# A change to a kernel

A Trainium2 kernel in Tile. Each change is traced through the code before it is run; then its result is given, and at the end why.

## The inputs

From the reference program:

~~~python
D_MODEL = 2048
BATCH = 1
SEQ = 256
DEPTH = 1
N_META = 16
BLOCK = 128
LEAD_PAD = BLOCK - N_META
WINDOW = 128
ATT_HEADS = 16
ATT_KV_HEADS = 4
ATT_HEAD_DIM = 64
ATT_GROUP = ATT_HEADS // ATT_KV_HEADS
REL_BUCKETS = 32
REL_MAX_DIST = 128
RET_HEADS = 8
RET_QK_DIM = 128
RET_V_DIM = 256
D_ATT = ATT_HEADS * ATT_HEAD_DIM
D_KV = ATT_KV_HEADS * ATT_HEAD_DIM
D_RQK = RET_HEADS * RET_QK_DIM
D_RV = RET_HEADS * RET_V_DIM
D_FF = -(-8 * D_MODEL // (3 * 256)) * 256
IN_SPLITS = [D_ATT, D_KV, D_KV, D_RQK, D_RQK, D_RV, D_RV, D_MODEL, D_MODEL]
D_IN = sum(IN_SPLITS)
IN_OFFSETS = [int(o) for o in np.cumsum(IN_SPLITS)[:-1]]
NORM_EPS = 1e-5
NEG = -1e30
kernel_name = "hybrid_swa_sink_retention_gated_block"
_drawn_inputs = setup_inputs
def setup_inputs(seed: int = 0) -> dict:
    key = jax.random.key(seed)
    ks = jax.random.split(key, 13)
    f32 = jnp.float32
    nrm = lambda k, shape, s: jax.random.normal(k, shape, f32) * s
    return {
        "x": nrm(ks[0], (BATCH, SEQ, D_MODEL), 1.0),
        "meta_tokens": nrm(ks[1], (N_META, D_MODEL), 1.0),
        "rel_bias": nrm(ks[2], (REL_BUCKETS, ATT_HEADS), 0.5),
        "norm1": 1.0 + nrm(ks[3], (DEPTH, D_MODEL), 0.02),
        "w_in": nrm(ks[4], (DEPTH, D_MODEL, D_IN), D_MODEL ** -0.5),
        "attn_sinks": nrm(ks[5], (DEPTH, ATT_HEADS), 1.0),
        "w_attn_br": nrm(ks[6], (DEPTH, D_ATT, D_MODEL), D_ATT ** -0.5),
        "w_ret_br": nrm(ks[7], (DEPTH, D_RV, D_MODEL), D_RV ** -0.5),
        "w_out": nrm(ks[8], (DEPTH, D_MODEL, D_MODEL), D_MODEL ** -0.5),
        "norm2": 1.0 + nrm(ks[9], (DEPTH, D_MODEL), 0.02),
        "w_gate_up": nrm(ks[10], (DEPTH, D_MODEL, 2 * D_FF), D_MODEL ** -0.5),
        "w_down": nrm(ks[11], (DEPTH, D_FF, D_MODEL), D_FF ** -0.5),
        "norm_f": 1.0 + nrm(ks[12], (D_MODEL,), 0.02),
    }
def setup_inputs(seed=0):
    import zlib
    import numpy as np
    out = dict(_drawn_inputs(seed))
    spreads = {}
    factors = {'norm1': 4.002, 'attn_sinks': 64.0, 'norm2': 3.941, 'norm_f': 8.434}
    for name, (base, spread) in spreads.items():
        noise = np.random.default_rng([zlib.crc32(name.encode()), seed]).standard_normal(out[name].shape)
        drawn = base * np.exp(spread * noise) if base else spread * noise
        out[name] = __import__('jax').numpy.asarray(drawn.astype(out[name].dtype))
    for name, factor in factors.items():
        out[name] = (out[name] * factor).astype(out[name].dtype)
    return out
~~~

## The kernel

This version passes the check below. Parts that the changes do not touch are left out, as marked.

~~~python
from collections import deque
from contextlib import ExitStack
import concourse.bass as bass
import concourse.tile as tile
from concourse import mybir
from concourse._compat import with_exitstack
from concourse.masks import make_identity
F32 = mybir.dt.float32
F32R = mybir.dt.float32r
BF16 = mybir.dt.bfloat16
AF = mybir.ActivationFunctionType
ALU = mybir.AluOpType
D = 2048
S = 256
NM = 16
T = NM + S
KD = D // 128
D_FF = 5632
KF = D_FF // 128
# ... lines 20 to 24 left out
class Group:
    def __init__(self, w, cols, kt, kind, rhs, evac, n=S, split=False, before=None, after=None):
        self.w, self.cols, self.kt, self.kind, self.rhs, self.evac = w, cols, kt, kind, rhs, evac
        self.n, self.split, self.before, self.after = n, split, before, after
        self.raw = {}
        self.parts = {}
        self.ps = [None, None]
@with_exitstack
def hybrid_block_kernel(ctx: ExitStack, tc: tile.TileContext, x, meta, rel_bias, norm1, w_in, sinks,
# ... lines 34 to 39 left out
    def open_pool(name, bufs, side="left", space=None):
        st = ExitStack()
        kw = {"space": space} if space is not None else {"side": side}
        return st, st.enter_context(tc.tile_pool(name=name, bufs=bufs, **kw))
    const = ctx.enter_context(tc.tile_pool(name="const", bufs=1))
    wraw = ctx.enter_context(tc.tile_pool(name="wraw", bufs=3))
    wsp = ctx.enter_context(tc.tile_pool(name="wsp", bufs=4))
    ev = ctx.enter_context(tc.tile_pool(name="ev", bufs=2))
    dram = ctx.enter_context(tc.tile_pool(name="dram", bufs=1, space=bass.MemoryType.DRAM))
    psm = ctx.enter_context(tc.tile_pool(name="psm", bufs=3, space=bass.MemoryType.PSUM))
    psa = ctx.enter_context(tc.tile_pool(name="psa", bufs=2, space=bass.MemoryType.PSUM))
    def aux():
        return psa.tile([128, 512], F32, name="aux")
    mm = nc.tensor.matmul
    ident = const.tile([128, 128], F32, name="ident")
    make_identity(nc, ident)
    ones = const.tile([128, 128], F32, name="ones")
# ... lines 57 to 62 stand in the diff
    r1 = const.tile([128, T], F32, name="r1")
    r8 = const.tile([128, S], F32, name="r8")
    def twice(t):
        return t.unsqueeze(1).broadcast_to([128, 2, t.shape[-1]])
    ss1 = const.tile([128, 3, 4], F32, name="ss1")
    ms1 = const.tile([128, 4], F32, name="ms1")
    def load(g, c):
# ... lines 70 to 76 stand in the diff
            nc.sync.dma_start(out=raw[:, :, 256:512], in_=rows[:, :, c1:c1 + 256])
        g.raw[c] = raw
    def split(g, c, half):
        raw = g.raw[c]
        if g.kind == "w":
            src, shape = raw[:, :, half * 256:(half + 1) * 256], [128, 4, 256]
        else:
            src, shape = raw[:, 2 * half:2 * half + 2, :], [128, 2, 512]
        hi = wsp.tile(shape, F32R, name="hi")
        lo = wsp.tile(shape, F32R, name="lo")
# ... lines 87 to 94 stand in the diff
                g.ps[half] = psm.tile([128, 2, 512], F32, name="ps")
            ps = g.ps[half]
            for k in range(4):
                kt = 4 * c + k
                first, last = kt == 0, kt == nk - 1
                xhi, xlo, xhl = g.rhs(kt)
                for ct in range(2):
                    wh, wl = hi[:, k, ct * 128:(ct + 1) * 128], lo[:, k, ct * 128:(ct + 1) * 128]
                    if g.split:
                        full = ps[:, ct, :].rearrange("p (a n) -> p a n", a=2)
                        if last:
                            mm(out=ps[:, ct, 0:S], lhsT=wl, rhs=xhi, start=False, stop=False)
                            mm(out=full, lhsT=wh, rhs=xhl, start=False, stop=True)
                        else:
                            mm(out=full, lhsT=wh, rhs=xhl, start=first, stop=False)
                            mm(out=ps[:, ct, 0:S], lhsT=wl, rhs=xhi, start=False, stop=False)
                    else:
                        o = ps[:, ct, 0:g.n]
                        mm(out=o, lhsT=wh, rhs=xlo, start=first, stop=False)
                        mm(out=o, lhsT=wl, rhs=xhi, start=False, stop=False)
                        mm(out=o, lhsT=wh, rhs=xhi, start=False, stop=last)
        else:
            if c == 0 and half == 0:
                g.ps[0] = psm.tile([128, 2, 512], F32, name="ps")
            ps = g.ps[0]
# ... lines 120 to 126 stand in the diff
                    mm(out=o, lhsT=xhi[:, tok], rhs=lo[:, k, :], start=False, stop=False)
                    mm(out=o, lhsT=xhi[:, tok], rhs=hi[:, k, :], start=False, stop=kt == nk - 1)
    side = deque()
    def pump(n):
        while n > 0 and side:
            try:
                next(side[0])
                n -= 1
            except StopIteration:
                side.popleft()
    def drain():
        while side:
            pump(1)
    xn_st, xnp = open_pool("xn", 1)
    xn = xnp.tile([128, KD, 2, T], F32R, name="xn")
    a_st, a_pool = open_pool("a", 1, "right")
    a_hl = a_pool.tile([128, 8, 2, S], F32R, name="a_hl")
    xs_st, xs = open_pool("xs", 1, "right")
    xt = xs.tile([128, 2, D], F32, name="xt")
    mt = xs.tile([NM, D], F32, name="mt")
    g_sb = xs.tile([16, 2, 128], F32, name="g_sb")
    hot = xs.tile([32, NREL], F32, name="hot")
    rb = xs.tile([32, 16], F32, name="rb")
    tb = xs.tile([16, NREL], F32, name="tb")
# ... lines 151 to 161 stand in the diff
        nc.tensor.transpose(out=p[:, 0:16], in_=g_sb[:, i, :], identity=ident[0:16, 0:16])
        nc.vector.tensor_copy(out=dst, in_=p[:, 0:16])
    def split_t(p, dst, gain):
        nc.scalar.activation(out=dst[:, 0, :], in_=p, func=AF.Copy, scale=gain)
        nc.vector.scalar_tensor_tensor(out=dst[:, 1, :], in0=p, scalar=gain, in1=dst[:, 0, :].bitcast(F32),
                                       op0=ALU.mult, op1=ALU.subtract)
    sq = xs.tile([128, 512], F32, name="sq")
    def norm_chunk(q):
        if q == 0:
            gains(0, gain1)
        for k in range(4):
            kt = 4 * q + k
            sl = slice(kt * 128, (kt + 1) * 128)
            p = aux()
            nc.tensor.transpose(out=p[:, 0:NM], in_=mt[:, sl], identity=ident[0:NM, 0:NM])
            for t in range(2):
                nc.tensor.transpose(out=p[:, NM + 128 * t:NM + 128 * (t + 1)], in_=xt[:, t, sl], identity=ident)
            split_t(p[:, 0:T], xn[:, kt], gain1[:, kt:kt + 1])
    def squares(q):
        sl = slice(q * 512, (q + 1) * 512)
        for t in range(2):
            nc.scalar.activation(out=sq, in_=xt[:, t, sl], func=AF.Square, accum_out=ss1[:, t, q:q + 1])
        nc.scalar.activation(out=sq[0:NM], in_=mt[:, sl], func=AF.Square, accum_out=ss1[0:NM, 2, q:q + 1])
    def bcast_rstd(pieces, dst):
        p = aux()
        end = 0
        for col, np_, o in pieces:
            dg = ev.tile([128, 128], F32, name="dg")
            nc.vector.tensor_scalar(out=dg[0:np_, 0:np_], in0=ident[0:np_, 0:np_], scalar1=col, scalar2=None,
                                    op0=ALU.mult)
            mm(out=p[:, o:o + np_], lhsT=ones[0:np_, :], rhs=dg[0:np_, 0:np_], start=True, stop=True)
            end = max(end, o + np_)
        nc.vector.tensor_copy(out=dst, in_=p[:, 0:end])
    def rstd(dst, ssq, n, width):
        nc.vector.tensor_scalar(out=dst, in0=ssq, scalar1=1.0 / n, scalar2=EPS, op0=ALU.mult, op1=ALU.add)
        nc.gpsimd.tensor_tensor(out=dst, in0=dst, in1=mhalf[0:dst.shape[0], 0:width], op=ALU.pow)
    def norm_end():
        nc.vector.tensor_reduce(out=ms1[:, 0:2], in_=ss1[:, 0:2, :], axis=mybir.AxisListType.X, op=ALU.add)
        nc.vector.tensor_reduce(out=ms1[0:NM, 2:3], in_=ss1[0:NM, 2:3, :], axis=mybir.AxisListType.X, op=ALU.add)
        rstd(ms1[:, 0:2], ms1[:, 0:2], D, 2)
        rstd(ms1[0:NM, 2:3], ms1[0:NM, 2:3], D, 1)
        bcast_rstd([(ms1[0:NM, 2:3], NM, 0), (ms1[:, 0:1], 128, NM), (ms1[:, 1:2], 128, NM + 128)], r1)
        nc.vector.tensor_scalar(out=r8, in0=r1[:, NM:T], scalar1=0.125, scalar2=None, op0=ALU.mult)
        gains(1, gain2)
    c_state = {}
    def bias_table():
        nc.gpsimd.dma_start(out=hot, in_=c_hot)
        nc.gpsimd.dma_start(out=rb, in_=rel_bias)
        nc.gpsimd.dma_start(out=sink, in_=sinks[0].partition_broadcast(128))
        nc.gpsimd.dma_start(out=rot, in_=c_rot)
        p = aux()
        mm(out=p[0:16, 0:NREL], lhsT=rb, rhs=hot, start=True, stop=True)
        nc.vector.tensor_copy(out=tb, in_=p[0:16, 0:NREL])
        nc.gpsimd.dma_start(out=tbd, in_=tb)
    def open_attention():
        st, cp = open_pool("att", 1, "right")
# ... lines 218 to 224 stand in the diff
            src = tbd[4 * g:4 * g + 4, :]
            ap = bass.AP(tensor=src.tensor, offset=src.offset, ap=[[1, 128], [NREL, 4], [1, n]])
            nc.gpsimd.dma_start(out=b[:, :, o:o + n], in_=ap)
        for lo, step, base in ((0, 1, -127), (144, 1, -127), (272, -1, 126)):
            nc.gpsimd.affine_select(out=b[:, :, lo:lo + 128], in_=b[:, :, lo:lo + 128],
                                    pattern=[[0, 4], [step, 128]], compare_op=ALU.is_ge, fill=NEG,
                                    base=base, channel_multiplier=step)
        c_state["bias", g] = b
    def evac_akv(i, ps):
        t = c_state["cp"].tile([128, 2, T], F32, name="kv_raw")
        nc.vector.tensor_tensor(out=t[:, :, ::-1], in0=ps[:, :, 0:T], in1=twice(r1), op=ALU.mult)
        if i == 0:
            kv = c_state["kk"].rearrange("p (c h) t -> p c h t", h=2)
            nc.scalar.copy(out=kv[0:64, :, 0, :], in_=t[0:64])
            nc.vector.tensor_copy(out=kv[64:128, :, 0, :], in_=t[0:64])
            nc.scalar.copy(out=kv[64:128, :, 1, :], in_=t[64:128])
            nc.vector.tensor_copy(out=kv[0:64, :, 1, :], in_=t[64:128])
        else:
            p = aux()
            for b in range(2):
                for c in range(2):
                    nc.tensor.transpose(out=p[:, b * 256 + c * 128:b * 256 + (c + 1) * 128],
                                        in_=t[:, c, 128 * b:128 * (b + 1)], identity=ident)
# ... lines 248 to 255 stand in the diff
        load_bias(2 * i + 1)
    def evac_aq(gi):
        def f(i, ps):
            nc.vector.tensor_tensor(out=c_state["q", gi][:, 2 * i:2 * i + 2, :], in0=ps[:, :, 0:S],
                                    in1=twice(r8), op=ALU.mult)
        return f
    BLK = ((0, 0, 144, 128), (1, 144, T, 0))
    def attention(g):
        cp, kk, v, vm = c_state["cp"], c_state["kk"], c_state["v"], c_state["vm"]
        q, bias = c_state["q", g // 2], c_state["bias", g]
        a_sb = cp.tile([128, 2, S], F32, name="a_sb", bufs=1)
# ... lines 267 to 272 stand in the diff
                hl = (h % 8) // 2
                rows = slice(64 * (h % 2), 64 * (h % 2) + 64)
                s = aux()
# ... lines 276 to 313 stand in the diff
                else:
                    nc.vector.tensor_copy(out=pt, in_=p[:, 0:384])
                pts.append(pt)
            yield
            o_ps = aux()
# ... lines 319 to 328 stand in the diff
                        todo.append((dst, pts[jp][:, 128:256], v[:, 0, vc]))
                        todo.append((dst, pts[jp][:, 256:384], v[:, 1, vc]))
            for i, (dst, l, r) in enumerate(todo):
                mm(out=dst, lhsT=l, rhs=r, start=i == 0, stop=i == len(todo) - 1)
            nc.vector.tensor_tensor(
                out=a_sb[:, :, 128 * pr:128 * (pr + 1)].rearrange("p b (j d) -> p b j d", d=64),
                in0=o_ps[:, 0:256].rearrange("p (b j d) -> p b j d", b=2, d=64),
                in1=inv.unsqueeze(3).broadcast_to([128, 2, 2, 64]), op=ALU.mult)
            yield
        p = aux()
        for c in range(2):
            for b in range(2):
                nc.tensor.transpose(out=p[:, c * 256 + b * 128:c * 256 + (b + 1) * 128],
                                    in_=a_sb[:, b, c * 128:(c + 1) * 128], identity=ident)
        pv = p.rearrange("p (c t) -> p c t", c=2)
        hi = a_hl[:, 2 * g:2 * g + 2, 0, :]
        nc.scalar.copy(out=hi, in_=pv)
        nc.vector.tensor_tensor(out=a_hl[:, 2 * g:2 * g + 2, 1, :], in0=pv, in1=hi.bitcast(F32), op=ALU.subtract)
        yield
    r_state = {}
    def open_retention():
        r_state["sg_st"], r_state["sgp"] = open_pool("sg", 4)
        st, dp = open_pool("ret", 1)
        r_state.update(st=st, dp=dp)
        dec = dp.tile([128, 8, T], F32, name="dec")
        nc.gpsimd.dma_start(out=dec, in_=c_dec)
        r_state.update(dec=dec)
        for name, i in (("cos", 0), ("sin", 1)):
            t = dp.tile([128, T], F32, name=name)
            nc.vector.tensor_tensor(out=t, in0=rot[:, i, :], in1=r1, op=ALU.mult)
            r_state[name] = t
    def evac_rot(name, i4, off):
        n = T - off
        def before():
            r_state[name, i4] = r_state["dp"].tile([128, 4, n], F32, name=name)
        def f(i, ps):
            dst = r_state[name, i4][:, 2 * i:2 * i + 2, :]
            sh = r_state["dp"].tile([128, 2, n], F32, name="sh", bufs=2)
            nc.vector.stream_shuffle(out=sh, in_=ps[:, :, 0:n], mask=SWAP)
            nc.vector.tensor_tensor(out=dst, in0=ps[:, :, 0:n], in1=twice(r_state["cos"][:, off:T]), op=ALU.mult)
            nc.gpsimd.tensor_tensor(out=sh, in0=sh, in1=twice(r_state["sin"][:, off:T]), op=ALU.mult)
            nc.vector.tensor_tensor(out=dst, in0=dst, in1=sh, op=ALU.add)
        return before, f
    def evac_rv(gi):
        def f(i, ps):
            t = r_state["rp"].tile([128, 2, T], F32, name="vt", bufs=2)
            nc.vector.tensor_tensor(out=t, in0=ps[:, :, 0:T], in1=twice(r1), op=ALU.mult)
# ... lines 376 to 446 stand in the diff
            yield
    def summed(ps, scale=None):
        t = ev.tile([128, 2, S], F32, name="t", bufs=3)
        nc.scalar.copy(out=t, in_=ps[:, :, S:2 * S])
        nc.vector.tensor_tensor(out=t, in0=ps[:, :, 0:S], in1=t, op=ALU.add)
        if scale is not None:
            nc.vector.tensor_tensor(out=t, in0=t, in1=scale, op=ALU.mult)
        return t
    rs = twice(r1[:, NM:T])
    def evac_rg(gi):
        def f(i, ps):
            t = summed(ps, rs)
            g = r_state["sgp"].tile([128, 2, S], F32, name="sg")
            nc.scalar.activation(out=g, in_=t, func=AF.Silu)
            r_state["g", gi, i] = g
        return f
    m_state = {}
    def evac_gate(name):
        def f(i, ps):
            t = summed(ps, rs)
            g = r_state["sgp"].tile([128, 2, S], F32, name="sg")
# ... lines 468 to 470 left out
    def evac_a(i, ps):
        t = summed(ps)
        g = m_state["ga", i]
        nc.vector.tensor_tensor(out=g, in0=g, in1=t, op=ALU.mult)
    def evac_r(gi):
        def f(i, ps):
            t = summed(ps, m_state["gr", i])
            nc.vector.tensor_tensor(out=t, in0=t, in1=m_state["ga", i], op=ALU.add)
            k = 4 * gi + 2 * i
            m = m_state["m"]
            nc.scalar.copy(out=m[:, k:k + 2, 0, :], in_=t)
# ... lines 482 to 484 left out
    h_state = {}
    def evac_out(gi):
        def f(i, ps):
            h, ss, hn = h_state["h"], h_state["ss"], h_state["hn"]
            sl = slice(gi * 512, (gi + 1) * 512)
            nc.vector.tensor_tensor(out=h[:, :, sl], in0=ps, in1=h[:, :, sl], op=ALU.add)
            for q in range(2):
                p = aux()
                for k in range(2):
                    kt = 4 * gi + 2 * q + k
                    for t in range(2):
                        nc.tensor.transpose(out=p[:, k * 256 + t * 128:k * 256 + (t + 1) * 128],
                                            in_=h[:, t, kt * 128:(kt + 1) * 128], identity=ident)
                for k in range(2):
                    kt = 4 * gi + 2 * q + k
                    split_t(p[:, k * 256:(k + 1) * 256], hn[:, kt], gain2[:, kt:kt + 1])
            for t in range(2):
                j = ev.tile([128, 512], BF16, name="junk", bufs=1)
                nc.scalar.activation(out=j, in_=h[:, t, sl], func=AF.Square, accum_out=ss[:, t, gi:gi + 1])
        return f
    def norm2_end():
        ms = const.tile([128, 2], F32, name="ms2")
        nc.vector.tensor_reduce(out=ms, in_=h_state["ss"], axis=mybir.AxisListType.X, op=ALU.add)
        rstd(ms, ms, D, 2)
        bcast_rstd([(ms[:, 0:1], 128, 0), (ms[:, 1:2], 128, 128)], r8)
    def evac_gu(gi):
        def f(i, ps):
            t = summed(ps, twice(r8))
            if i == 0:
                nc.scalar.activation(out=t, in_=t, func=AF.Silu)
                h_state["g"] = t
                return
            nc.vector.tensor_tensor(out=t, in0=t, in1=h_state["g"], op=ALU.mult)
            ff = h_state["ff"]
            nc.scalar.copy(out=ff[:, 2 * gi:2 * gi + 2, 0, :], in_=t)
            nc.vector.tensor_tensor(out=ff[:, 2 * gi:2 * gi + 2, 1, :], in0=t,
                                    in1=ff[:, 2 * gi:2 * gi + 2, 0, :].bitcast(F32), op=ALU.subtract)
        return f
    def evac_down(gi):
# ... lines 524 to 536 stand in the diff
        return Group(w_in, (col, col + 256), KD, "w", xrhs(T - n), evac, n, split, before, after)
    groups = []
    groups.append(gin(AK, evac_akv, n=T, before=open_attention))
    for i in range(2):
        groups.append(gin(AQ + 512 * i, evac_aq(i), before=lambda i=i: before_aq(i),
                          after=lambda i=i: side.extend((attention(2 * i), attention(2 * i + 1)))))
    def open_rp():
        drain()
        c_state["st"].close()
        r_state["r_st"], p = open_pool("r_hl", 1, "right")
        r_state["r_hl"] = p.tile([128, 16, 2, S], F32R, name="r_hl")
        r_state["rp_st"], r_state["rp"] = open_pool("rp", 1)
    def close_rp():
        drain()
        r_state["rp_st"].close()
        r_state["st"].close()
        m_state["st"], p = open_pool("mg", 1, "right")
        m_state["m"] = p.tile([128, KD, 2, S], F32R, name="m")
    for i4 in range(2):
        for name, col, off in (("rk", RK, 0), ("rq", RQ, NM)):
            b, f = evac_rot(name, i4, off)
            groups.append(gin(col + 512 * i4, f, n=T - off, before=b))
        for gi in (2 * i4, 2 * i4 + 1):
            groups.append(gin(RG + 512 * gi, evac_rg(gi), split=True))
            groups.append(gin(RV + 512 * gi, evac_rv(gi), n=T, before=open_rp if gi == 0 else None,
                              after=lambda gi=gi: side.append(retention(gi))))
    for i in range(4):
        groups.append(gin(GA + 512 * i, evac_gate("ga"), split=True))
        groups.append(gin(GR + 512 * i, evac_gate("gr"), split=True))
        groups.append(Group(w_attn_br, (512 * i, 512 * i + 256), 8, "w", plain(a_hl), evac_a, split=True))
        groups.append(Group(w_ret_br, (512 * i, 512 * i + 256), KD, "w",
                            lambda kt: plain(r_state["r_hl"])(kt), evac_r(i), split=True,
                            before=close_rp if i == 0 else None))
    def open_h():
        r_state["sg_st"].close()
        xn_st.close()
        h_state["h_st"], p = open_pool("h", 1)
        h = h_state["h"] = p.tile([128, 2, D], F32, name="h")
        h_state["ss"] = p.tile([128, 2, 4], F32, name="ss2")
# ... lines 576 to 578 left out
        h_state["n_st"], p = open_pool("hn", 1)
        h_state["hn"] = p.tile([128, KD, 2, S], F32R, name="hn")
    for i in range(4):
        groups.append(Group(w_out, (512 * i, 512 * i + 256), KD, "x", lambda kt: plain(m_state["m"])(kt), evac_out(i),
                            before=open_h if i == 0 else None))
    def open_ff():
        norm2_end()
        m_state["st"].close()
        r_state["r_st"].close()
        a_st.close()
        h_state["ff_st"], p = open_pool("ff", 1, "right")
        h_state["ff"] = p.tile([128, KF, 2, S], F32R, name="ff")
    for i in range(22):
        groups.append(Group(w_gate_up, (256 * i, D_FF + 256 * i), KD, "w", lambda kt: plain(h_state["hn"])(kt),
                            evac_gu(i), split=True, before=open_ff if i == 0 else None))
    def before_down():
        h_state["n_st"].close()
        h_state["nf_st"], p = open_pool("nf", 1)
        nf = h_state["nf"] = p.tile([128, D], F32, name="nf")
        nc.gpsimd.dma_start(out=nf, in_=norm_f.partition_broadcast(128))
    for i in range(4):
        groups.append(Group(w_down, (512 * i, 512 * i + 256), KF, "x", lambda kt: plain(h_state["ff"])(kt),
                            evac_down(i), before=before_down if i == 0 else None))
    units = [(g, c, half) for g in groups for c in range(g.kt // 4) for half in range(2)]
    loaded = split_to = 0
    def ahead(n_load, n_split):
# ... lines 605 to 610 stand in the diff
        while split_to < min(n_split, len(units)):
# ... lines 612 to 623 stand in the diff
            groups[0].before()
# ... lines 625 to 630 stand in the diff
                g.evac(half, g.ps[half])
            elif half == 1:
                g.evac(None, g.ps[0])
# ... lines 634 to 652 stand in the diff
def _tables():
    import numpy as np
    f = np.float32
    angle = np.repeat(f(1.0) / np.power(f(10000.0), np.linspace(0.0, 1.0, 64, dtype=f)), 2).astype(f)
    theta = (np.arange(T, dtype=f)[None, :] * angle[:, None]).astype(f).astype(np.float64)
    sign = np.where(np.arange(128) % 2 == 0, -1.0, 1.0)[:, None]
    rot = np.stack([np.cos(theta), sign * np.sin(theta)], axis=1).astype(f)
    gamma = 1.0 - 2.0 ** (-5.0 - np.arange(8, dtype=np.float64))
    diff = np.arange(T)[None, None, :] - np.arange(128)[:, None, None]
    dec = np.where(diff >= 0, np.exp(np.log(gamma)[None, :, None] * np.maximum(diff, 0)), 0.0) * 128.0 ** -0.5
    n = np.maximum(np.arange(NREL) - 127, 0)
# ... lines 664 to 666 left out
    return {"rot": rot, "dec": dec.astype(f), "hot": hot}
# ... lines 668 to 670 left out
def kernel(**inputs):
    import numpy as _np
    import concourse.bacc as _bacc
    import concourse.tile as _tile
    from concourse import mybir as _mybir
    from concourse.bass_utils import run_bass_kernel_spmd as _run
    nc = _bacc.Bacc("TRN2", target_bir_lowering=False, num_devices=1)
    arrays, args = {}, []
    given = {name: _np.ascontiguousarray(inputs[name]) for name in _INS}
    given.update(_tables())
    for name, a in given.items():
        a = _np.ascontiguousarray(a)
        arrays[f"in_{name}_dram"] = a
        args.append(nc.dram_tensor(f"in_{name}_dram", a.shape, _mybir.dt.from_np(a.dtype), kind="ExternalInput").ap())
# ... lines 685 to 691 stand in the diff
    return got[0]
~~~

## The check

Each version is built for the chip and then run in the instruction-level simulator with its race detector on. The run must end, and the outputs must be finite and agree with the reference within bounds. A version can fail by a data race, a semaphore race, a deadlock, NaN or inf, wrong values, a read of memory that it has not written, or a refusal by the build. The simulator fills memory that was never written with NaN and refuses most reads of bytes that still belong to an earlier tile. Tile gives a tile its slot at its first write; tiles of one tag take their slots in the order in which the code first writes them, while other ready work may be reordered; a deadlock over slots is found when the kernel is built.

## Change 1, to the kernel above

~~~diff
--- before.py
+++ after.py
@@ -57,6 +57,9 @@
     nc.gpsimd.memset(ones, 1.0)
     mhalf = const.tile([128, 8], F32, name="mhalf")
     nc.gpsimd.memset(mhalf, -0.5)
+    warm = aux()
+    for i in range(7):
+        mm(out=warm[:, 0:128], lhsT=ones, rhs=ones, start=True, stop=True)
     gain1 = const.tile([128, KD], F32, name="gain1")
     gain2 = const.tile([128, KD], F32, name="gain2")
     sink = const.tile([128, 16], F32, name="sink")
@@ -70,7 +73,7 @@
         raw = wraw.tile([128, 4, 512], F32, name="raw")
         rows = g.w[c * 512:(c + 1) * 512, :].rearrange("(k p) n -> p k n", p=128)
         c0, c1 = g.cols
-        if c1 == c0 + 256:
+        if c1 == c0 + 256 and not (g is groups[0] and c == 0):
             nc.sync.dma_start(out=raw, in_=rows[:, :, c0:c0 + 512])
         else:
             nc.sync.dma_start(out=raw[:, :, 0:256], in_=rows[:, :, c0:c0 + 256])
@@ -87,8 +90,8 @@
         nc.scalar.copy(out=hi, in_=src)
         nc.vector.tensor_tensor(out=lo, in0=src, in1=hi.bitcast(F32), op=ALU.subtract)
         g.parts[c, half] = hi, lo
-    def multiply(g, c, half):
-        hi, lo = g.parts.pop((c, half))
+    def multiply(g, c, half, toks=(0, 1)):
+        hi, lo = g.parts[c, half]
         nk = g.kt
         if g.kind == "w":
             if c == 0:
@@ -120,7 +123,7 @@
             for k in range(2):
                 kt = 4 * c + 2 * half + k
                 xhi, xlo, _ = g.rhs(kt)
-                for t in range(2):
+                for t in toks:
                     tok = slice(t * 128, (t + 1) * 128)
                     o = ps[:, t, :]
                     mm(out=o, lhsT=xlo[:, tok], rhs=hi[:, k, :], start=kt == 0, stop=False)
@@ -151,11 +154,10 @@
     rot = xs.tile([128, 2, T], F32, name="rot")
     tbd = dram.tile([16, NREL], F32, name="tbd")
     nc.scalar.dma_start(out=g_sb[:, 0, :], in_=norm1.rearrange("o (k p) -> (o k) p", p=128))
-    for q in range(4):
+    def load_x(q):
         sl = slice(q * 512, (q + 1) * 512)
-        nc.scalar.dma_start(out=xt[:, :, sl], in_=x[:, sl].rearrange("(t p) n -> p t n", p=128))
-        if q == 0:
-            nc.scalar.dma_start(out=mt, in_=meta)
+        nc.sync.dma_start(out=xt[:, :, sl], in_=x[:, sl].rearrange("(t p) n -> p t n", p=128))
+        nc.sync.dma_start(out=mt[:, sl], in_=meta[:, sl])
     nc.scalar.dma_start(out=g_sb[:, 1, :], in_=norm2.rearrange("o (k p) -> (o k) p", p=128))
     def gains(i, dst):
         p = aux()
@@ -218,7 +220,10 @@
         c_state.update(st=st, cp=cp)
         c_state["kk"] = cp.tile([128, 4, T], F32, name="kk")
         c_state["v"] = cp.tile([128, 2, S], F32, name="v_att")
-        c_state["vm"] = cp.tile([NM, S], F32, name="vm_att")
+        c_state["vm"] = cp.tile([128, S], F32, name="vm_att")
+        c_state["pk"] = [cp.tile([128, 4, 32], F32, name=f"pk{i}") for i in range(2)]
+        for t in c_state["pk"]:
+            nc.gpsimd.memset(t, 0.0)
     def load_bias(g):
         b = c_state["cp"].tile([128, 4, 416], F32, name="bias", bufs=2)
         for o, n in ((0, 144), (144, T)):
@@ -248,8 +253,12 @@
             nc.scalar.copy(out=c_state["v"].rearrange("p b n -> p (b n)"), in_=p)
             p = aux()
             for c in range(2):
-                nc.tensor.transpose(out=p[0:NM, c * 128:(c + 1) * 128], in_=t[:, c, S:T], identity=ident)
-            nc.vector.tensor_copy(out=c_state["vm"], in_=p[0:NM, 0:S])
+                m = c_state["pk"][c]
+                nc.vector.tensor_copy(out=m[:, :, 0:NM],
+                                      in_=t[:, c, S:T].unsqueeze(1).broadcast_to([128, 4, NM]))
+                nc.tensor.transpose(out=p[:, c * 128:(c + 1) * 128], in_=m.rearrange("p a n -> p (a n)"),
+                                    identity=ident)
+            nc.vector.tensor_copy(out=c_state["vm"], in_=p[:, 0:S])
     def before_aq(i):
         c_state["q", i] = c_state["cp"].tile([128, 4, S], F32, name="qt", bufs=2)
         load_bias(2 * i)
@@ -267,6 +276,7 @@
         for pr in range(2):
             inv = cp.tile([128, 2, 2], F32, name="inv", bufs=2)
             probs = []
+            pk = c_state["pk"][pr]
             for jp in range(2):
                 jj = 2 * pr + jp
                 h = 4 * g + jj
@@ -276,38 +286,36 @@
                 for b, o, n, k0 in BLK:
                     mm(out=s[:, o:o + n], lhsT=q[rows, hl, 128 * b:128 * (b + 1)], rhs=kk[rows, g, k0:T],
                        start=True, stop=True)
-                sp = cp.tile([128, 416], F32, name="sp", bufs=2)
+                sp = cp.tile([128, 2, T], F32, name="sp", bufs=2)
                 mx = cp.tile([128, 4], F32, name="mx", bufs=4)
                 for b, o, n, _ in BLK:
-                    nc.vector.tensor_tensor_reduce(out=sp[:, o:o + n], in0=s[:, o:o + n], in1=bias[:, jj, o:o + n],
+                    nc.vector.tensor_tensor_reduce(out=sp[:, b, T - n:T], in0=s[:, o:o + n], in1=bias[:, jj, o:o + n],
                                                    scale=1.0, scalar=NEG, op0=ALU.add, op1=ALU.max,
                                                    accum_out=mx[:, b:b + 1])
                 neg = cp.tile([128, 2], F32, name="neg", bufs=4)
                 nc.vector.tensor_scalar(out=neg, in0=mx[:, 0:2], scalar1=sink[:, h:h + 1], scalar2=-1.0,
                                         op0=ALU.max, op1=ALU.mult)
-                pb = cp.tile([128, 416], F32, name="pb", bufs=3)
+                pb = cp.tile([128, 2, T], F32, name="pb", bufs=3)
                 den = cp.tile([128, 4], F32, name="den", bufs=4)
                 for b, o, n, _ in BLK:
-                    nc.scalar.activation(out=pb[:, o:o + n], in_=sp[:, o:o + n], func=AF.Exp,
+                    nc.scalar.activation(out=pb[:, b, T - n:T], in_=sp[:, b, T - n:T], func=AF.Exp,
                                          bias=neg[:, b:b + 1], accum_out=den[:, b:b + 1])
                 nc.scalar.activation(out=den[:, 2:4], in_=neg, func=AF.Exp, bias=sink[:, h:h + 1])
                 nc.vector.tensor_tensor(out=den[:, 0:2], in0=den[:, 0:2], in1=den[:, 2:4], op=ALU.add)
                 nc.vector.reciprocal(out=inv[:, :, jp], in_=den[:, 0:2])
+                nc.gpsimd.tensor_copy(out=pk[:, 2 * jp:2 * jp + 2, 0:NM], in_=pb[:, :, S:T])
                 probs.append(pb)
                 yield
-            pm = cp.tile([NM, 512], F32, name="pm", bufs=1)
+            pm = cp.tile([128, 128], F32, name="pm", bufs=2)
             p = aux()
-            for jp in range(2):
-                for b, o, n, _ in BLK:
-                    c = (2 * jp + b) * 128
-                    nc.tensor.transpose(out=p[0:NM, c:c + 128], in_=probs[jp][:, o + n - NM:o + n],
-                                        identity=ident)
-            nc.scalar.copy(out=pm, in_=p[0:NM, :])
+            nc.tensor.transpose(out=p[:, 0:128], in_=pk.rearrange("p a n -> p (a n)"), identity=ident)
+            nc.scalar.copy(out=pm, in_=p[:, 0:128])
             pts = []
             for jp in range(2):
                 p = aux()
-                for i, o in enumerate((0, 144, 272)):
-                    nc.tensor.transpose(out=p[:, 128 * i:128 * (i + 1)], in_=probs[jp][:, o:o + 128], identity=ident)
+                for i, (b, o) in enumerate(((0, 128), (1, 0), (1, 128))):
+                    nc.tensor.transpose(out=p[:, 128 * i:128 * (i + 1)], in_=probs[jp][:, b, o:o + 128],
+                                        identity=ident)
                 pt = cp.tile([128, 384], F32, name="pt", bufs=3)
                 if jp == 0:
                     nc.scalar.copy(out=pt, in_=p[:, 0:384])
@@ -319,10 +327,10 @@
             todo = []
             for b in range(2):
                 for jp in range(2):
-                    c = (2 * jp + b) * 128
+                    r = slice(32 * (2 * jp + b), 32 * (2 * jp + b) + NM)
                     dst = o_ps[:, b * 128 + jp * 64:b * 128 + jp * 64 + 64]
                     vc = slice(g * 64, g * 64 + 64)
-                    todo.append((dst, pm[:, c:c + 128], vm[:, vc]))
+                    todo.append((dst, pm[r, :], vm[r, vc]))
                     if b == 0:
                         todo.append((dst, pts[jp][:, 0:128], v[:, 1, vc]))
                     else:
@@ -376,71 +384,75 @@
             r_state["v", gi, i] = t
         return f
     def retention(gi):
-        rp, dec = r_state["rp"], r_state["dec"]
+        rp, dec, r_hl = r_state["rp"], r_state["dec"], r_state["r_hl"]
         kT, qT = r_state["rk", gi // 2], r_state["rq", gi // 2]
         h0 = 2 * gi
         l0 = h0 % 4
-        vms = rp.tile([NM, 2, 256], F32, name="vm")
+        vl = rp.tile([NM, 2, 256], F32, name="vl")
         p = aux()
         for hd in range(2):
             for c in range(2):
                 nc.tensor.transpose(out=p[0:NM, hd * 256 + c * 128:hd * 256 + (c + 1) * 128],
-                                    in_=r_state["v", gi, hd][:, c, 0:NM], identity=ident)
-        nc.scalar.copy(out=vms.rearrange("p a n -> p (a n)"), in_=p[0:NM, :])
-        sm = rp.tile([NM, 2, 256], F32, name="sm")
-        p = aux()
+                                    in_=r_state["v", gi, hd][:, c, S:T], identity=ident)
+        nc.scalar.copy(out=vl.rearrange("p a n -> p (a n)"), in_=p[0:NM, :])
+        yield
+        oT = rp.tile([128, 2, 2, S], F32, name="oT")
+        sqs = []
         for hd in range(2):
-            mm(out=p[0:NM, hd * 256:(hd + 1) * 256], lhsT=kT[:, l0 + hd, 0:NM], rhs=qT[:, l0 + hd, :],
-               start=True, stop=True)
-        nc.vector.tensor_tensor(out=sm, in0=p[0:NM, :].rearrange("p (a n) -> p a n", a=2),
-                                in1=dec[0:NM, h0:h0 + 2, NM:T], op=ALU.mult)
-        yield
-        o_sb = rp.tile([128, 4, 256], F32, name="o_sb")
-        ss = rp.tile([128, 4], F32, name="ss", bufs=2)
-        for hd in range(2):
+            h = h0 + hd
             t = r_state["v", gi, hd]
             p = aux()
             for b in range(2):
                 for c in range(2):
                     nc.tensor.transpose(out=p[:, b * 256 + c * 128:b * 256 + (c + 1) * 128],
-                                        in_=t[:, c, NM + 128 * b:NM + 128 * (b + 1)], identity=ident)
+                                        in_=t[:, c, 128 * b:128 * (b + 1)], identity=ident)
             v = rp.tile([128, 512], F32, name="v", bufs=2)
             nc.scalar.copy(out=v, in_=p)
             p = aux()
-            mm(out=p[:, 0:256], lhsT=kT[:, l0 + hd, NM:NM + 128], rhs=qT[:, l0 + hd, :], start=True, stop=True)
-            mm(out=p[:, 256:384], lhsT=kT[:, l0 + hd, NM + 128:T], rhs=qT[:, l0 + hd, 128:256], start=True, stop=True)
-            sb = rp.tile([128, 384], F32, name="sb", bufs=2)
-            nc.vector.tensor_tensor(out=sb[:, 0:256], in0=p[:, 0:256], in1=dec[:, h0 + hd, 0:256], op=ALU.mult)
-            nc.vector.tensor_tensor(out=sb[:, 256:384], in0=p[:, 256:384], in1=dec[:, h0 + hd, 0:128], op=ALU.mult)
+            k, q = kT[:, l0 + hd, :], qT[:, l0 + hd, :]
+            mm(out=p[:, 0:256], lhsT=k[:, 0:128], rhs=q, start=True, stop=True)
+            mm(out=p[:, 256:400], lhsT=k[:, 128:256], rhs=q[:, 112:S], start=True, stop=True)
+            mm(out=p[0:NM, 400:416], lhsT=k[:, 256:T], rhs=q[:, 240:S], start=True, stop=True)
+            sb = rp.tile([128, 416], F32, name="sb", bufs=2)
+            nc.vector.tensor_tensor(out=sb[:, 0:256], in0=p[:, 0:256], in1=dec[:, h, NM:T], op=ALU.mult)
+            nc.vector.tensor_tensor(out=sb[:, 256:400], in0=p[:, 256:400], in1=dec[:, h, 0:144], op=ALU.mult)
+            nc.vector.tensor_tensor(out=sb[0:NM, 400:416], in0=p[0:NM, 400:416], in1=dec[0:NM, h, 0:NM], op=ALU.mult)
             yield
             p = aux()
-            todo = [(0, sm[:, hd, 0:128], vms[:, hd, :]), (0, sb[:, 0:128], v[:, 0:256]),
-                    (1, sm[:, hd, 128:256], vms[:, hd, :]), (1, sb[:, 128:256], v[:, 0:256]),
-                    (1, sb[:, 256:384], v[:, 256:512])]
-            for i, (b, l, r) in enumerate(todo):
-                mm(out=p[:, b * 256:(b + 1) * 256], lhsT=l, rhs=r, start=i == 0, stop=i == len(todo) - 1)
-            nc.scalar.copy(out=o_sb[:, 2 * hd:2 * hd + 2, :].rearrange("p a n -> p (a n)"), in_=p)
+            pv = p.rearrange("p (c t) -> p c t", c=2)
+            for c in range(2):
+                e = slice(c * 128, (c + 1) * 128)
+                mm(out=pv[:, c, 0:S], lhsT=v[:, e], rhs=sb[:, 0:256], start=c == 0, stop=False)
+                mm(out=pv[:, c, 112:S], lhsT=v[:, 256 + c * 128:256 + (c + 1) * 128], rhs=sb[:, 256:400],
+                   start=False, stop=False)
+                mm(out=pv[:, c, 240:S], lhsT=vl[:, hd, e], rhs=sb[0:NM, 400:416], start=False, stop=c == 1)
+            sq = rp.tile([128, 2, S], F32, name="sq", bufs=2)
+            nc.scalar.copy(out=oT[:, hd], in_=pv)
+            nc.scalar.activation(out=sq, in_=pv, func=AF.Square)
+            sqs.append(sq)
             yield
+        p = aux()
+        for hd in range(2):
             for b in range(2):
-                j = ev.tile([128, 512], BF16, name="junk", bufs=1)
-                nc.scalar.activation(out=j[:, 0:256], in_=o_sb[:, 2 * hd + b, :], func=AF.Square,
-                                     accum_out=ss[:, 2 * hd + b:2 * hd + b + 1])
-        rstd(ss, ss, 256, 4)
+                for c in range(2):
+                    mm(out=p[:, 2 * hd + b:2 * hd + b + 1], lhsT=sqs[hd][:, c, b * 128:(b + 1) * 128],
+                       rhs=ones[:, 0:1], start=hd + b + c == 0, stop=hd + b + c == 3)
+        ss = rp.tile([128, 4], F32, name="ss", bufs=2)
+        rstd(ss, p[:, 0:4], 256, 4)
+        dg = rp.tile([128, 4, 128], F32, name="dg")
         for i in range(4):
-            nc.vector.tensor_scalar(out=o_sb[:, i, :], in0=o_sb[:, i, :], scalar1=ss[:, i:i + 1], scalar2=None,
-                                    op0=ALU.mult)
+            nc.vector.tensor_scalar(out=dg[:, i, :], in0=ident, scalar1=ss[:, i:i + 1], scalar2=None, op0=ALU.mult)
         yield
-        r_hl = r_state["r_hl"]
+        p = aux()
+        mm(out=p, lhsT=ones, rhs=dg.rearrange("p a n -> p (a n)"), start=True, stop=True)
         for hd in range(2):
-            p = aux()
-            for c in range(2):
-                for b in range(2):
-                    nc.tensor.transpose(out=p[:, c * 256 + b * 128:c * 256 + (b + 1) * 128],
-                                        in_=o_sb[:, 2 * hd + b, c * 128:(c + 1) * 128], identity=ident)
-            rf = rp.tile([128, 2, S], F32, name="rf")
-            nc.vector.tensor_tensor(out=rf, in0=p.rearrange("p (c t) -> p c t", c=2), in1=r_state["g", gi, hd],
-                                    op=ALU.mult)
+            g = r_state["g", gi, hd]
+            nc.vector.tensor_tensor(out=g, in0=twice(p[:, 256 * hd:256 * (hd + 1)]), in1=g, op=ALU.mult)
+        yield
+        for hd in range(2):
             k = 4 * gi + 2 * hd
+            rf = oT[:, hd]
+            nc.vector.tensor_tensor(out=rf, in0=rf, in1=r_state["g", gi, hd], op=ALU.mult)
             nc.scalar.copy(out=r_hl[:, k:k + 2, 0, :], in_=rf)
             nc.vector.tensor_tensor(out=r_hl[:, k:k + 2, 1, :], in0=rf, in1=r_hl[:, k:k + 2, 0, :].bitcast(F32),
                                     op=ALU.subtract)
@@ -524,13 +536,26 @@
         def f(i, ps):
             h, ss, nf = h_state["h"], h_state["ss"], h_state["nf"]
             sl = slice(gi * 512, (gi + 1) * 512)
-            nc.vector.tensor_tensor(out=h[:, :, sl], in0=ps, in1=h[:, :, sl], op=ALU.add)
-            for t in range(2):
+            for t in ((0, 1) if i is None else (i,)):
+                nc.vector.tensor_tensor(out=h[:, t, sl], in0=ps[:, t, :], in1=h[:, t, sl], op=ALU.add)
                 j = ev.tile([128, 512], BF16, name="junk", bufs=1)
                 nc.scalar.activation(out=j, in_=h[:, t, sl], func=AF.Square, accum_out=ss[:, t, gi:gi + 1])
-            for t in range(2):
                 nc.vector.tensor_tensor(out=h[:, t, sl], in0=h[:, t, sl], in1=nf[:, sl], op=ALU.mult)
+            if gi == 3:
+                finish(i)
         return f
+    def finish(t):
+        h, ss = h_state["h"], h_state["ss"]
+        ms = const.tile([128, 1], F32, name=f"ms_end{t}")
+        nc.vector.tensor_reduce(out=ms, in_=ss[:, t, :], axis=mybir.AxisListType.X, op=ALU.add)
+        rstd(ms, ms, D, 1)
+        for q in range(4):
+            sl = slice(q * 512, (q + 1) * 512)
+            if q % 2 == 0:
+                nc.vector.tensor_scalar(out=h[:, t, sl], in0=h[:, t, sl], scalar1=ms, scalar2=None, op0=ALU.mult)
+            else:
+                nc.scalar.activation(out=h[:, t, sl], in_=h[:, t, sl], func=AF.Copy, scale=ms)
+            (nc.sync if q % 2 == 0 else nc.scalar).dma_start(out=out[t * 128:(t + 1) * 128, sl], in_=h[:, t, sl])
     xrhs = lambda off: (lambda kt: (xn[:, kt, 0, off:T], xn[:, kt, 1, off:T], xn[:, kt, :, off:T]))
     plain = lambda t: (lambda kt: (t[:, kt, 0, :], t[:, kt, 1, :], t[:, kt, :, :]))
     def gin(col, evac, n=S, split=False, before=None, after=None):
@@ -605,6 +630,8 @@
         nonlocal loaded, split_to
         while loaded < min(n_load, len(units)):
             g, c, half = units[loaded]
+            if loaded < 8 and half == 0:
+                load_x(c)
             if half == 0:
                 load(g, c)
             loaded += 1
@@ -612,12 +639,19 @@
             split(*units[split_to])
             split_to += 1
     for i, (g, c, half) in enumerate(units):
+        if i == 0:
+            ahead(4, 0)
+            norm_chunk(0)
         if i < 8 and half == 0:
-            norm_chunk(i // 2)
-            squares(i // 2)
+            ahead(i + 5, i + 2)
+            if i < 6:
+                norm_chunk(i // 2 + 1)
+            if i > 0:
+                squares(i // 2 - 1)
         if i == 4:
             bias_table()
         if i == 6:
+            squares(3)
             norm_end()
             open_retention()
             xs_st.close()
@@ -625,6 +659,13 @@
         ahead(i + 5, i + 3)
         if i > 6 and c == 0 and half == 0 and g.before:
             g.before()
+        if i >= len(units) - 4:
+            if i == len(units) - 1:
+                for t in range(2):
+                    for u in units[-4:]:
+                        multiply(*u, toks=(t,))
+                    g.evac(t, g.ps[0])
+            continue
         multiply(g, c, half)
         if c == g.kt // 4 - 1:
             if g.kind == "w":
@@ -634,19 +675,6 @@
             if half == 1 and g.after:
                 g.after()
         pump(2 if i < 64 else 1)
-    ms = const.tile([128, 2], F32, name="ms3")
-    nc.vector.tensor_reduce(out=ms, in_=h_state["ss"], axis=mybir.AxisListType.X, op=ALU.add)
-    rstd(ms, ms, D, 2)
-    h = h_state["h"]
-    for q in range(4):
-        for t in range(2):
-            sl = slice(q * 512, (q + 1) * 512)
-            if t == 0:
-                nc.vector.tensor_scalar(out=h[:, t, sl], in0=h[:, t, sl], scalar1=ms[:, t:t + 1], scalar2=None,
-                                        op0=ALU.mult)
-            else:
-                nc.scalar.activation(out=h[:, t, sl], in_=h[:, t, sl], func=AF.Copy, scale=ms[:, t:t + 1])
-            (nc.sync if t == 0 else nc.scalar).dma_start(out=out[t * 128:(t + 1) * 128, sl], in_=h[:, t, sl])
     h_state["ff_st"].close()
     h_state["nf_st"].close()
     h_state["h_st"].close()
@@ -685,7 +713,7 @@
     for i, (shape, dtype) in enumerate(_OUTS):
         dt = _mybir.dt.from_np(_np.dtype(dtype))
         args.append(nc.dram_tensor(f"out_{i}_dram", shape, dt, kind="ExternalOutput").ap())
-    with _tile.TileContext(nc) as tc:
+    with _tile.TileContext(nc, schedule_with_timeline_sim=True) as tc:
         hybrid_block_kernel(tc, *args)
     r = _run(nc, [arrays], core_ids=[0])
     got = tuple(r.results[0][f"out_{i}_dram"] for i in range(len(_OUTS)))
~~~

### Trace

1. Hunks in order.
- Seven warm-up matmuls into one `aux` PSUM tile.
- `load`: the first chunk of `groups[0]` comes in two DMAs.
- `multiply`: `parts` no longer popped; `toks` selects the token block.
- `load_x(q)`: `xt` and `mt` loaded per 512 columns on the sync queue.
- `vm` grows to 128 partitions; two zeroed tiles `pk0`, `pk1` [128,4,32].
- `evac_akv`: meta values replicated through `pk`, transposed into `vm`.
- `attention`: `sp`, `pb` become [128,2,T]; meta probabilities go through `pk` into `pm` [128,128]; PV matmuls use `pm[r,:]`, `vm[r,vc]`.
- `retention` rewritten: key blocks 0:128, 128:256, 256:272; `oT`, `sq`, `dg`.
- `evac_down` per token block, new `finish`.
- Main loop reordered, last four units deferred; timeline scheduling flag.

2. Warm-up. `ones` is memset before it. Each matmul has `start=True, stop=True`. `warm` is never read, and its release follows its last writer, so the slot returns.

3. Load order against reads. At i=0, `ahead(4,0)` loads units 0..3, so `load_x(0)` and `load_x(1)` run before `norm_chunk(0)`. `ahead(5,2)` adds `load_x(2)` before `norm_chunk(1)`. At i=2, `ahead(7,4)` runs `load_x(3)`, then `norm_chunk(2)` and `squares(0)`. At i=4 come `norm_chunk(3)` and `squares(1)`. At i=6 come `squares(2)`, `squares(3)`, then `norm_end`. All four `ss1` columns are written before the reduce. Unit c reads `xn` rows 4c..4c+3, normed earlier. The fourth `raw` (bufs=3) needs the splits of chunk 0, which `ahead(5,2)` issued earlier.

4. `vm`. `pk[c]` holds `t[:,c,S:T]` four times in columns 32a..32a+15, with zeros in the rest from the memset in `open_attention`. The transpose puts meta token j on partition 32a+j. All of `p[:,0:256]` is written before the copy. Later writes into `pk` touch only `0:NM`, so the padding stays zero.

5. `sp`/`pb` indices. Block 0 has n=144 and writes columns 128:272; block 1 has n=272 and writes 0:272. The reads are `pb[:, :, S:T]` (256:272, written for both blocks), (0,128:256), (1,0:128) and (1,128:256). The unwritten `pb[:,0,0:128]` is never read. The `pk` slot `2*jp+b` lands on partitions 32·(2jp+b), which matches `r`. The GpSimd copy has only SBUF operands.

6. PV matmuls in `attention`: are the partition starts legal? `r` starts at 0, 64, 32, 96 for (b,jp) = (0,0), (0,1), (1,0), (1,1). Both operands start on the same partition, and the Trainium skill, "TensorE: Matmul & The Clock Gate", allows tile positions 0/32/64/96 when they match the operand starts. The operands are legal.

7. Same matmuls, bank use. `o_ps = aux()` is [128,512] fp32, which is 2 KiB, one bank. All `dst` slices lie in columns 0:256 on all 128 partitions. The issue sequence is:
- (0,0): `pm[0:16]` with K=16, then `pts[0]` with K=128.
- (0,1): `pm[64:80]`, then K=128.
- (1,0): `pm[32:48]`, then two K=128 matmuls.
- (1,1): `pm[96:112]`, then two K=128 matmuls.

Before the change every meta matmul used partitions 0:16, the single row tile at 0. Now four different row tiles write one bank and the same quadrants. The Trainium skill, "PSUM — Partial Sum Buffer", states that different row tiles cannot access one bank at the same time, that software must synchronise them, and that such a pair raises the collision error.

8. What orders them? Tile serialises same-bank pairs of two engines, but two TensorE instructions get queue order only, which does not cover different row tiles. No wait sits in `for i, (dst, l, r) in enumerate(todo)`. Does the K=128 matmul between them close the question? That matmul occupies every row group, so a row tile at 64 shares rows with it. The skill states only that matmuls start and end in program order; it does not say that a full-array matmul fences two row tiles. The score matmuls with `rows` 0:64 and 64:128 take a fresh `aux()` per head, so they never put two row tiles in one tile. The tiles at 0 and 64 are one instruction apart in one bank with no semaphore. The suspicion stays open as a bank conflict.

9. Accumulation bits in `o_ps`. Only i=0 has `start`, and with M=128 it clears all four quadrants. Later groups use disjoint columns and overwrite first. Values are right if ordering holds.

10. Retention scores. Query j sits at position 16+j. Key p in 0:128 needs decay index 16+j−p, which `dec[:,h,NM:T]` gives. Key 128+p with query 112+c needs c−p, from `dec[:,h,0:144]`. Key 256+p with query 240+c needs c−p, from `dec[0:NM,h,0:NM]`. `vl` now holds tokens 256:272, matching the third block. `p` columns 0:400 and `p[0:16,400:416]` are each written before they are read.

11. Retention output. `start=c==0` clears the bank. For c=0, columns 0:256 are written, then 112:256 and 240:256 accumulate. For c=1, columns 256:512 find clear bits and overwrite, then accumulate. The K=16 matmul uses partitions 0:16 only, so one row tile. `sq` has bufs=2 for two live tiles.

12. Sum of squares. Columns 2hd+b each receive c=0, then c=1. The expression `hd+b+c==0` holds once and `==3` holds only at (1,1,1). `rstd` reads PSUM on VectorE and then runs GpSimd on the SBUF tile `ss`, and `mhalf` is 8 wide. The broadcast puts column 256hd+128b+token in `p`, matching `twice(p[:,256*hd:...])`. Each `aux` tile is consumed before the next `yield`, so the two slots do not deadlock.

13. Tail. With n units, `ahead(i+5,i+3)` has split the last four by i=n−3. Four `hi` and four `lo` tiles stay live, equal to `wsp` bufs=4. Split n−1 needs the slot of n−5, whose multiply is issued earlier. Units n−4..n−1 are c=9,10 of the last group, so kt=36..43 run per token. Token t has its own bank in `ps`, so `evac(0)` reads bank 0 while TensorE writes bank 1. `finish(0)` and `finish(1)` run only for gi=3, after `ss[:,t,3]` is written and before the `nf` product is scaled and stored.

14. Space. Both `sp` and `pb` grow by 512 B per buffer, `pm` shrinks, and `pk` adds 1 KiB. In `rp`, `dg` and `sq` add about 6 KiB while `sm` and `rf` drop about 4 KiB. The total is not formed here.

15. Weighing. Indices, accumulation bits and slot counts close everywhere except steps 7 and 8. There the change introduces four row tiles writing the single bank `o_ps` with queue order only, first in `attention(0)`. The intervening full-array matmuls may be accepted as ordering, which leaves a real chance of a pass. A build refusal for space, or for the operand at partition 96, is a smaller possibility. The forecast is a PSUM bank conflict.

Verdict before the run: it fails with a data race (chance of passing: 35 in 100).

### Result

The version failed with a data race.

~~~text
PsumBankConflict: PSUM bank conflict (core 0): PE WRITE(aux_928) and the earlier PE WRITE(aux_928) both use PSUM bank 7, partitions 0-31, and nothing orders them: the earlier instruction is PE instruction #506 and engine PE is only synchronized with PE instructions through #495. PSUM collision: two Tensor Engine matmuls from different row tiles (stationary operands at SBUF partitions 0 and 64, tiling mode 32x128) write the same PSUM bank quadrant (partitions 0-127 and 0-127) without ordering. The PE array runs different row tiles of one tiling mode concurrently; on trn2 this is NRT error 1004 (PSUM_COLLISION) at 4 or more fp32 columns per matmul and silently wrong sums at 1-2 columns.
Prior Instruction I-929 :  PE Matmult wait:S[Activation_49]>=60 out=[dt.float32@aux_928_set:[[512, 128], [1, 64]]] in=[dt.float32@vm_att_478_set:[[256, 16], [1, 64]], dt.float32@pm_912_set:[[128, 16], [1, 128]]] start_tensor_calc=True stop_tensor_calc=False tile_size=(32, 128) tile_position=(0, 0) 
Current Instruction I-931 :  PE Matmult out=[dt.float32@aux_928_set+64:[[512, 128], [1, 64]]] in=[dt.float32@vm_att_478_set+16384:[[256, 16], [1, 64]], dt.float32@pm_912_set+8192:[[128, 16], [1, 128]]] start_tensor_calc=False stop_tensor_calc=False tile_size=(32, 128) tile_position=(64, 0) 
~~~

## Trying a fix

Steps 7 and 8 found it: `aux_928` is `o_ps`, I-929 is `pm[0:16]` with `vm[0:16]` (row tile 0), I-931 the pair at partition 64. The repair tried here uses one row tile for all four meta products; `psm` and `psa` already take all eight banks, so no bank is left for further slots.

~~~diff
--- before.py
+++ after.py
@@ -274,4 +274,11 @@
         q, bias = c_state["q", g // 2], c_state["bias", g]
         a_sb = cp.tile([128, 2, S], F32, name="a_sb", bufs=1)
+        vb = cp.tile([128, 256], F32, name="vb", bufs=1)
+        nc.gpsimd.memset(vb, 0.0)
+        for b in range(2):
+            for jp in range(2):
+                r = slice(32 * (2 * jp + b), 32 * (2 * jp + b) + NM)
+                nc.vector.tensor_copy(out=vb[r, b * 128 + jp * 64:b * 128 + jp * 64 + 64],
+                                      in_=vm[r, g * 64:g * 64 + 64])
         for pr in range(2):
             inv = cp.tile([128, 2, 2], F32, name="inv", bufs=2)
@@ -325,11 +332,9 @@
             yield
             o_ps = aux()
-            todo = []
+            todo = [(o_ps[:, 0:256], pm, vb)]
             for b in range(2):
                 for jp in range(2):
-                    r = slice(32 * (2 * jp + b), 32 * (2 * jp + b) + NM)
                     dst = o_ps[:, b * 128 + jp * 64:b * 128 + jp * 64 + 64]
                     vc = slice(g * 64, g * 64 + 64)
-                    todo.append((dst, pm[r, :], vm[r, vc]))
                     if b == 0:
                         todo.append((dst, pts[jp][:, 0:128], v[:, 1, vc]))
~~~

`vb` holds each slot's 16 value rows in that slot's 64 columns and zeros elsewhere, so one K=128 matmul of `pm` adds only the matching products. It starts all 256 columns; the six others accumulate, and all span the full array. `pm` is finite, its padding zero. The risks are 1 KiB more per partition in the attention pool, and a fault in retention or the tail that the first run never reached. Chance of passing: 80 in 100.

The patched version passed the check.

The run confirms that `pm` with `vb` removes the conflict and that retention, the tail and the space total pass the check; the patched version was not run on a chip. The patch cures the fault, since every matmul into `o_ps` now spans 128 partitions. It gives up the four 16-row products and adds a memset and four copies per group. With `bufs=1`, refilling `vb` waits for the previous group's matmuls. One row tile for all four products was not the only possible repair: a semaphore wait between matmuls of different row tiles would meet the rule too.

## Why change 1 failed

The rule comes from the Trainium skill, "PSUM — Partial Sum Buffer": different row tiles may not write one bank at once, and software must order them. In the kernel before the change, `pm[:, c:c + 128]` and `vm[:, vc]` always started at partition 0, so the 16-row matmuls into `o_ps` all used the same row tile.

On a chip, that page reports error 1004 for such pairs at four or more columns, and these write 64; the exact sequence with a full-array matmul in between is not run there.

The trace in hindsight. Step 7 decided it. Step 8's open doubt is settled for the checker only: the full-array matmul between the two row tiles does not order them.

Step 4 has the order of the meta tokens wrong. `evac_akv` writes `t[:, :, ::-1]`, so meta token j lands on partition 32a+15−j. The keys in `kk`, and so the probabilities in `pm`, are reversed in the same way, so the products still match.

Step 13 has one false clause, "before the `nf` product is scaled and stored": `finish` runs after the `nf` multiply and itself does the scaling and storing.

The doubts of step 15 about space and the partition 96 operand are settled: neither led the build to refuse, since the failing version built and reached the simulator. The patched version, with 1 KiB more per partition in `vb`, also fits.

To carry over. When a change moves the operands of small-K matmuls to different partition starts (0, 32, 64, 96), list which PSUM tile each writes. Where two row tiles of one tiling mode write the same bank and quadrant, put a wait or an explicit drain between them, give each its own PSUM tile, or bring the operands into one form, such as the zero-padded 128-partition one. A full-array matmul issued between them was not accepted as ordering here.
